# A change to a kernel

A Trainium2 kernel in raw Bass. Each change is traced through the code before it is run; then its result is given, and at the end why.

## The inputs

From the reference program:

~~~python
D_MODEL = 2048
BATCH = 1
SEQ = 256
DEPTH = 1
DEC_BATCH = 1
DEC_SEQ = 64
PAST_LEN = 512
CHUNK = 64
EPS = 1e-6
F_FLOOR = 1e-30
D_MIX = D_MODEL
SSD_WIDTH = D_MIX // 2
SSD_HEAD_DIM = 64
SSD_HEADS = SSD_WIDTH // SSD_HEAD_DIM
SSD_GROUPS = 2
SSD_STATE = 64
CONV_WIDTH = 4
CONV_CH = SSD_WIDTH + 2 * SSD_GROUPS * SSD_STATE
HG_WIDTH = D_MIX // 4
HG_HEADS = 4
HG_HEAD_DIM = HG_WIDTH // HG_HEADS
HG_KEY_DIM = 128
HG_KEY_WIDTH = HG_HEADS * HG_KEY_DIM
S5_WIDTH = D_MIX - SSD_WIDTH - HG_WIDTH
S5_GROUP_CH = 16
S5_GROUPS = S5_WIDTH // S5_GROUP_CH
S5_STATE = 64
S5_MIN_NEG = -1e-4
N_EGROUPS = 4
EXPERTS_PER_GROUP = 8
N_EXPERTS = N_EGROUPS * EXPERTS_PER_GROUP
EXPERT_TOPK = 2
D_EXPERT = D_MODEL // 8
IN_SIZES = (SSD_WIDTH, CONV_CH, SSD_HEADS, HG_KEY_WIDTH, HG_KEY_WIDTH, HG_WIDTH, HG_WIDTH, S5_WIDTH)
IN_COLS = sum(IN_SIZES)
F32 = jnp.float32
kernel_name = 'hybrid_ssd_hgrn2_s5_hmoe_stream_step'
~~~

The reference program's inputs, by name, type and shape:

~~~text
x_prompt: float32 [1, 256, 2048]
x_sample: float32 [1, 64, 2048]
c_prompt: float32 [1, 2048]
c_sample: float32 [1, 2048]
state_conv: float32 [1, 1, 3, 1280]
state_ssd: float32 [1, 1, 16, 64, 64]
state_hgrn: float32 [1, 1, 4, 128, 128]
state_s5_re: float32 [1, 1, 32, 64]
state_s5_im: float32 [1, 1, 32, 64]
w_ada: float32 [1, 2048, 12288]
b_ada: float32 [1, 12288]
g_mix: float32 [1, 2048]
g_ffn: float32 [1, 2048]
w_in: float32 [1, 2048, 4880]
conv_w: float32 [1, 4, 1280]
conv_b: float32 [1, 1280]
ssd_dt_bias: float32 [1, 16]
ssd_a_log: float32 [1, 16]
ssd_d: float32 [1, 16]
ssd_norm_g: float32 [1, 1024]
hgrn_lb_raw: float32 [1, 512]
hgrn_norm_g: float32 [1, 4, 128]
s5_lam_re: float32 [1, 32, 64]
s5_lam_im: float32 [1, 32, 64]
s5_log_dt: float32 [1, 32]
s5_b_re: float32 [1, 32, 64, 16]
s5_b_im: float32 [1, 32, 64, 16]
s5_c_re: float32 [1, 32, 16, 64]
s5_c_im: float32 [1, 32, 16, 64]
s5_d: float32 [1, 512]
s5_w_glu: float32 [1, 512, 512]
s5_b_glu: float32 [1, 512]
w_out: float32 [1, 2048, 2048]
w_router_group: float32 [1, 2048, 4]
b_router_group: float32 [1, 4]
w_router_expert: float32 [1, 2048, 32]
b_router_expert: float32 [1, 32]
w_exp_gate: float32 [1, 32, 2048, 256]
w_exp_up: float32 [1, 32, 2048, 256]
w_exp_down: float32 [1, 32, 256, 2048]
g_final: float32 [2048]
~~~

## The kernel

This version passes the check below. Parts that the changes do not touch are left out, as marked.

~~~python
from contextlib import ExitStack
import concourse.bass as bass
from concourse import mybir
F32 = mybir.dt.float32
I32 = mybir.dt.int32
ALU = mybir.AluOpType
ACT = mybir.ActivationFunctionType
AX = mybir.AxisListType
P = 128
D = 2048
KD = D // P
TP, TS = 256, 64
T = TP + TS
CH = 64
NCH = T // CH
STREAMS = ((0, TP), (TP, T))
NXBC = 10
PADP, PADS = 3, 3 + TP + 3
TPAD = T + 6
Z, HQ, HF, HI, HG, U = 0, 8, 12, 16, 20, 24
NPROJ = 28
NH = 16
CW = 256
RING = 4
NOWHERE = 4095
NE = 32
# ... lines 27 to 33 stand in the diff
IN_CHUNKS += [(COL_HG + CW * i, HQ + 2 * i) for i in range(8)]
AFTER_HG = len(IN_CHUNKS)
IN_CHUNKS += [(COL_DT, None)]
AT_XBC = len(IN_CHUNKS)
IN_CHUNKS += [(1024 + CW * i, 100 + 2 * i) for i in range(5)]
# ... lines 39 to 45 left out
def make_plan():
# ... lines 47 to 71 left out
    ssd = [("ssd_gamma", 0), None]
    for c in range(NCH):
        if c % 2 == 0:
            ssd += [("ssd_nat", c // 2)] + ([None] if c else [])
        ssd += [("ssd_decay", c), None, ("ssd_y", c), None]
    ssd += [("ssd_norm", 0)]
    convs = []
    for item in s5 + hg + ssd:
# ... lines 80 to 92 left out
        after = [i for i in range(at, len(plan)) if plan[i][0] in ("in", "ada", "out")]
# ... lines 94 to 136 left out
def build(nc, a, o):
    ctx = ExitStack()
    with ctx:
# ... lines 140 to 142 left out
        def S(name):
            if name not in sems:
                sems[name] = ctx.enter_context(nc.semaphore(name))
            return sems[name]
        psum = ctx.enter_context(nc.psum_tensor("psum", [P, 8, 512], F32))
        def bank(b, cols=512, part=P, lo=0):
            return psum[0:part, b, lo:lo + cols]
        xT = sb("xT", [P, KD, T])
        hT = sb("hT", [P, KD, T])
        slot = sb("slot", [P, RING, KD * CW])
        mem = sb("mem", [P, NPROJ * T + NXBC * TPAD + 7808])
        sq = sb("sq", [P, 2, 2 * T])
        rinv = sb("rinv", [P, T])
        ident = sb("ident", [P, P])
        ones = sb("ones", [P, P])
# ... lines 158 to 165 left out
        BDT = sb("BDT", [P, 2, 4, P])
# ... lines 167 to 169 left out
        ab1 = sb("ab1", [P, KD, 2])
# ... lines 171 to 173 left out
        proj = mem[:, 0:NPROJ * T].rearrange("p (n t) -> p n t", n=NPROJ)
# ... lines 175 to 212 left out
        hflat = hT[:, :, :].rearrange("p k t -> p (k t)")
# ... lines 214 to 218 left out
        gate_up = [slot[:, 2 * h:2 * h + 2, :].rearrange("p w (k n) -> p w k n", k=KD) for h in range(2)]
        dn = [flat[:, 4096 * h:4096 * h + 4096].rearrange("p (f n) -> p f n", f=2) for h in range(2)]
        hn = flat[:, 8192:8192 + 3 * D].rearrange("p (j d) -> p j d", j=3)
        xe = [flat[:, 8192 + 2048 * i:10240 + 2048 * i].rearrange("p (k t) -> p k t", k=KD) for i in range(2)]
# ... lines 223 to 229 left out
        wr = flat[:, 18684:18684 + KD * 36].rearrange("p (k e) -> p k e", k=KD)
# ... lines 231 to 233 left out
        A1, A2, Mk, rk, ge, am = (sq[:, 0, 96 * i:96 * i + 96].rearrange("p (j e) -> p j e", j=3) for i in range(6))
        at_rank = sq[:, 1, 0:384].rearrange("p (c r) -> p c r", c=6)
        tok_of = rows[:, 0:384].rearrange("p (c j h w i) -> p c j h w i", c=2, j=3, h=2, w=2)
        count_f, tok_f = rows[:, 384:448], rows[:, 448:454].rearrange("p (c j) -> p c j", c=2)
        sg = sq[:, 1, 0:256]
        asb = sq[:, 1, 256:512]
        aTT = sq[:, 0, 0:256].rearrange("p (f s) -> p f s", f=2)
        acc = flat[:, 0:KD * T].rearrange("p (k t) -> p k t", k=KD)
# ... lines 242 to 248 left out
        b_ada, g_mix, g_ffn = parT[:, 0:96], parT[:, 96:112], parT[:, 112:128]
        p2 = parT[:, P:2 * P]
        conv_w = p2[:, 0:40].rearrange("p (j i) -> p j i", j=4)
        conv_b, ssd_g, lb_raw, hg_g, s5_d, s5_bg = (p2[:, x:y] for x, y in
                                                    ((40, 50), (50, 58), (58, 62), (62, 66), (66, 70), (70, 74)))
        g_fin, lam_re, lam_im = p2[:, 74:90], p2[:, 90:106], p2[:, 106:122]
        p3 = parT[:, 2 * P:3 * P]
# ... lines 256 to 261 stand in the diff
            return PLACES[n][0]
        def landing(n):
            return PLACES[n][2]
        def slot_free(n):
            return PLACES[n][1]
        last_in = ("in", len(IN_CHUNKS) - 1, 1)
        def conv_cols(t, n):
            return slice(t, t + n) if t < TP else slice(PADS - 3 + t - TP, PADS - 3 + t - TP + n)
        class Steps:
            def __init__(self, eng, name):
                self.eng, self.name, self.n = eng, name, {}
            def __call__(self, ins, sem=None, wait=True):
# ... lines 274 to 276 left out
                if wait:
# ... lines 278 to 285 left out
        def _(sp):
# ... lines 287 to 289 left out
            def dst(s, w=CW):
                return slot[:, s, 0:KD * w].rearrange("p (k n) -> p k n", k=KD)
# ... lines 292 to 294 left out
            def load_first(n):
                col = IN_CHUNKS[n][0]
                sp.dma_start(w_first[n].rearrange("p (k n) -> p k n", k=KD), w_in[:, :, col:col + CW])                  .then_inc(S("w_landed3"), 16)
# ... lines 298 to 371 left out
            sp.dma_start(o["y_sample"][0], ynat[0:TS, 2, :]).then_inc(S("stores"), 16)
# ... lines 373 to 375 left out
        def _(pool):
# ... lines 377 to 419 left out
            pool.wait_ge(S("x_transposed"), 12)
            pool.dma_start(wglu, a["s5_w_glu"][0].rearrange("(k p) m -> p k m", p=P)).then_inc(S("wglu_loaded"), 16)
            for b in range(8):
# ... lines 423 to 426 left out
                if b == 0:
                    pool.wait_ge(S("squares_used"), 8)
# ... lines 429 to 451 left out
            pool.wait_ge(S("hg_S"), 2 * NCH)
# ... lines 453 to 460 left out
            def add_pieces(pieces):
                for item in pieces:
                    m = 4 * item[1] + item[2]
                    pool.wait_ge(S("bulk_evac"), GROUP[item] + 1)
                    g.tensor_tensor(xT[:, m, :], xT[:, m, :], sq[:, OUT_PIECES.index(item) % 2, 0:T], ALU.add)\
                        .then_inc(S("x_part"), 1)
# ... lines 467 to 469 left out
            for s_, name in ((0, "conv_p"), (3, "conv_s")):
                pool.dma_start(o[name][0, 0], cvst[s_:s_ + 3, :]).then_inc(S("cv_saved"), 16)
# ... lines 472 to 478 left out
            pool.wait_ge(S("ssd_done"), NCH)
# ... lines 480 to 486 left out
            pool.wait_ge(S("ssd_S"), NCH)
# ... lines 488 to 517 left out
        def _(act):
# ... lines 519 to 549 left out
            def squares(src, i, tag):
                if i >= 2:
                    act.wait_ge(S("squares_used"), NORM[tag] + i - 1)
                st(s.activation(sq[:, i % 2, :].rearrange("p (k t) -> p k t", k=2), src, ACT.Square), "squares")
# ... lines 554 to 558 left out
            def shift_prompt(sh, k, scaled):
                act.wait_ge(S("h_scaled"), scaled)
                s.activation(hT[:, k, 0:TP], hT[:, k, 0:TP], ACT.Identity, bias=seg(sh)[:, k, 0:1],
                             scale=ab1[:, k, 0:1]).then_inc(S("h_prompt"), 1)
            take_rows(0, 2)
            for i in range(8):
                act.wait_ge(S("x_transposed"), 12)
                squares(xT[:, 2 * i:2 * i + 2, :], i, "n1")
            take_rows(1, 4)
            act.wait_ge(S("mean_square"), 1)
# ... lines 569 to 586 left out
            for e, (n, q) in enumerate(EARLY):
                act.wait_ge(S("bulk_done"), 18 if e == 0 else 17 + e)
                s.activation(proj[:, IN_CHUNKS[n][1] + q, :], bank(EARLY_BANK[e], T), ACT.Copy).then_inc(S("bulk_evac"), 1)
            def evac_in(n, q):
# ... lines 591 to 595 left out
                elif tile >= 100:
                    i = tile - 100 + q
                    st(s.activation(xbcp[:, i, PADP:PADP + TP], src[:, 0:TP], ACT.Copy))
                    s.activation(xbcp[:, i, PADS:PADS + TS], src[:, TP:T], ACT.Copy).then_inc(S("bulk_evac"), 1)
                else:
                    s.activation(proj[:, tile + q, :], src, ACT.Copy).then_inc(S("bulk_evac"), 1)
# ... lines 602 to 607 left out
            def seg_evac(part):
                act.wait_ge(S("bulk_done"), ORDER["turn", part] + 1)
                s.activation(seg(part).rearrange("p (g b) s -> p b g s", g=4),
# ... lines 611 to 620 left out
            def s5_out(b):
                if b % 2:
                    act.wait_ge(S("s5_gelu_arg"), b // 2 + 1)
                    st(s.activation(sq[:, 1, 0:T], sq[:, 1, 0:T], ACT.Sigmoid), "s5_gelu_sig")
            def s5_glu():
                for m in range(4):
# ... lines 627 to 629 left out
                    st(s.activation(rinv[:, :], psum[:, 4 + m, 0:T], ACT.Sigmoid, bias=s5_bg[:, m:m + 1]), "glu_sig")
# ... lines 631 to 651 left out
            def hg_out(hp):
                gate = flat[:, (HG + 2 * hp) * T:(HG + 2 * hp + 2) * T]
                st(s.activation(gate, gate, ACT.Silu), "hg_gate")
                for h in range(2):
                    act.wait_ge(S("hg_o"), 2 * hp + 2)
                    st(s.activation(sq[:, 0, h * T:h * T + T], psum[:, 4 + h, 0:T], ACT.Square), "hg_sq")
                for h in range(2):
                    act.wait_ge(S("hg_var"), 2 * hp + h + 1)
                    st(s.activation(rinv[:, :], rinv[:, :], ACT.Sqrt), "hg_root")
# ... lines 661 to 665 left out
            def ssd_gamma():
                act.wait_ge(S("conv_out"), 5)
                for lo, n in ((0, TP), (TP, TS)):
# ... lines 669 to 672 left out
            def out_evac(n, q):
# ... lines 674 to 679 left out
                else:
                    if i >= 2:
                        act.wait_ge(S("x_part"), i - 1)
                for s_, (lo, hi) in enumerate(STREAMS):
# ... lines 684 to 691 stand in the diff
                    rows = slice(64 * g, 64 * g + 64)
                    st(s.activation(EB[rows, :], psum[rows, 4 + g, :], ACT.Exp), "ssd_EB")
# ... lines 694 to 703 stand in the diff
                kind = item[0]
                if kind == "in":
                    evac_in(item[1], item[2])
                elif kind == "ada":
# ... lines 708 to 727 left out
                    ssd_dt()
                elif kind == "ssd_gamma":
                    ssd_gamma()
                elif kind == "ssd_decay":
# ... lines 732 to 744 stand in the diff
            for g_ in range(12):
                j, kg = g_ // 4, g_ % 4
                n = P if j < 2 else TS
                act.wait_ge(S("hn_turned"), g_ + 1)
                s.activation(hn[0:n, j, :].rearrange("p (b k a) -> p b k a", b=16, k=KD)[:, :, 4 * kg:4 * kg + 4, :],
# ... lines 750 to 752 left out
            act.dma_start(h2_dram[0:TP].rearrange("(j p) d -> p j d", p=P), hn[:, 0:2, :]).then_inc(S("h2_stored"), 16)
            act.dma_start(h2_dram[TP:T], hn[0:TS, 2, :]).then_inc(S("h2_stored"), 16)
# ... lines 755 to 765 left out
            for j in range(3):
                n = P if j < 2 else TS
# ... lines 768 to 771 left out
            with act.If(act.value_load(spill[0:1, :], min_val=0, max_val=2 * T) > 0):
# ... lines 773 to 775 left out
                act.dma_start(combB, comb_dram.rearrange("e t -> (e t)").unsqueeze(0).broadcast_to([P, NE * T]))\
# ... lines 777 to 781 left out
            for i in range(8):
                act.wait_ge(S("x_final"), 1)
                squares(xT[:, 2 * i:2 * i + 2, :], i, "n3")
            act.wait_ge(S("mean_square"), 4)
            st(s.activation(rinv[:, :], rinv[:, :], ACT.Sqrt), "root")
        @block.tensor
        def _(pe):
            mm, tr = nc.tensor.matmul, nc.tensor.transpose
            pe.wait_ge(S("consts_a"), 2)
            pe.wait_ge(S("setup_act"), 1)
            for k in range(KD):
# ... lines 793 to 795 left out
            def sum_squares(b, count, tag):
                for i in range(count):
                    pe.wait_ge(S("squares"), NORM[tag] + i + 1)
                    for q in range(2):
                        last = mm(bank(b, T), ones[:, :], sq[:, i % 2, q * T:q * T + T],
                                  start=(i == 0 and q == 0), stop=(i == count - 1 and q == 1))
                    last.then_inc(S("squares_used"), 1)
            def ada_mm(s_, lo, width, h, first, last):
                w = slot[:, s_, :].rearrange("p (k n) -> p k n", k=8)
                for kk in range(8):
                    c = kk % 4
                    done = mm(psum[32 * c:32 * c + width, 2, :], cT[:, 8 * h + kk, lo:lo + width], w[:, kk, :],
                              start=(first and kk < 4), stop=(last and kk >= 4))
# ... lines 809 to 836 left out
            for g in range(12):
                j, kg = g // 4, g % 4
                n = P if j < 2 else TS
                if g >= 4:
                    pe.wait_ge(S("x_transposed"), g - 3)
# ... lines 842 to 989 left out
            def hg_kd(hp):
                pe.wait_ge(S("hg_kd"), hp + 1)
                pe.wait_ge(S("hg_vn"), hp + 1)
                for h in range(2):
                    for q in range(3):
                        n = P if q < 2 else TS
                        last = tr(bank(6 + h, P, n, lo=q * P), hE[:, h * T + q * P:h * T + q * P + n], ident[:, :])
                    last.then_inc(S("hg_kd_turned"), 1)
            def hg_state(hp):
                pe.wait_ge(S("hg_kdn"), hp + 1)
                for c in range(NCH):
                    half = slice(CH * (c % 2), CH * (c % 2) + CH)
                    if c >= 2:
                        pe.wait_ge(S("hg_S"), NCH * hp + c - 1)
                    for h in range(2):
                        last = mm(bank(6 + c % 2, P, lo=h * P), kdn[half, h, c // 2, :], vn[half, h, c // 2, :],
                                  start=True, stop=True)
                    last.then_inc(S("hg_dS"), 1)
            def hg_out(hp):
                pe.wait_ge(S("hg_S"), NCH * (hp + 1))
                pe.wait_ge(S("hg_sc_used"), 7 * (hp + 1))
                for parity in range(2):
                    for h in range(2):
                        for c in range(parity, NCH, 2):
                            half = slice(CH * parity, CH * parity + CH)
                            out = bank(4 + h, CH, lo=c * CH)
                            pair = (h * 3 + c // 2) * CH
                            last = mm(out, vn[half, h, c // 2, :], hAT[half, pair:pair + CH], start=True, stop=(c == 0))
                            if c:
                                sl = c - 1 if c < 4 else 4
                                last = mm(out, hS[:, sl, 2 * hp + h, :], hq_[:, h * T + c * CH:h * T + c * CH + CH],
# ... lines 1021 to 1023 left out
                for h in range(2):
                    pe.wait_ge(S("hg_sq"), 2 * hp + h + 1)
                    mm(bank(6 + h, T), ones[:, :], sq[:, 0, h * T:h * T + T], start=True, stop=True)\
                        .then_inc(S("hg_ss"), 1)
            def ssd_gamma():
# ... lines 1029 to 1031 left out
                for q in range(3):
                    n = P if q < 2 else TS
# ... lines 1034 to 1040 left out
            def ssd_nat(q):
                n = P if q < 2 else TS
# ... lines 1043 to 1046 left out
                else:
                    pe.wait_ge(S("ssd_done"), 2 * q)
                cols = conv_cols(q * P, n)
                for i in range(8):
                    tr(bank(4 + i // 4, P, n, lo=(i % 4) * P), xbcp[:, i, cols], ident[:, :])
                tr(bank(6, P, n, lo=0), xbcp[:, 8, cols], ident[:, :])
                for g in range(2):
                    rows = slice(64 * g, 64 * g + 64)
                    for c in range(2 * q, min(2 * q + 2, NCH)):
                        c2 = c % 2
                        last = mm(psum[CH * c2:CH * c2 + CH, 6 + g, P:P + CH],
                                  xbcp[rows, 8, conv_cols(c * CH, CH)], xbcp[rows, 9, conv_cols(c * CH, CH)],
                                  start=True, stop=True)
                last.then_inc(S("ssd_nat"), 1)
            def ssd_decay(c):
                pe.wait_ge(S("ssd_diag"), c + 1)
                pe.wait_ge(S("ssd_nat_taken"), c // 2 + 1)
# ... lines 1064 to 1069 stand in the diff
                for g in range(2):
                    rows = slice(64 * g, 64 * g + 64)
                    last = mm(psum[rows, 7, :], bn[half, 64 * g:64 * g + 64], vd[half, 512 * g:512 * g + 512],
                              start=True, stop=True)
                last.then_inc(S("ssd_dS"), 1)
# ... lines 1075 to 1079 left out
                for h in range(NH):
                    last = mm(head_out(h), v_[half, h * 64:h * 64 + 64], W[half, h * CH:h * CH + CH],
                              start=(h < 2), stop=(c == 0 and h >= NH - 2), skip_group_check=True)
                if c:
                    sl = c - 1 if c < 4 else 4
                    for h in range(NH):
                        last = mm(head_out(h), aS[:, sl, (h % 8) * 64:(h % 8) * 64 + 64], ctil[:, h * CH:h * CH + CH],
                                  start=False, stop=(h >= NH - 2), skip_group_check=True)
                last.then_inc(S("ssd_y"), 1)
            for item in PLAN:
# ... lines 1090 to 1119 left out
                    ssd_gamma()
                elif kind == "ssd_nat":
                    ssd_nat(item[1])
                elif kind == "ssd_decay":
                    ssd_decay(item[1])
# ... lines 1125 to 1131 stand in the diff
                pe.wait_ge(S(f"w_landed{ring_slot(r)}"), landing(r))
                w = slot[:, ring_slot(r), :].rearrange("p (k n) -> p k n", k=8)
                for q in range(4):
                    m = 4 * n + q
                    if m >= 4:
                        pe.wait_ge(S("x_mixed"), 2 * (m - 3))
                    for k in range(8):
                        if m == 0:
# ... lines 1140 to 1146 stand in the diff
                pe.wait_ge(S("h_prompt"), KD + k + 1)
                pe.wait_ge(S("h_sample"), KD + k + 1)
                last = mm(bank(0, T, 36), wr[:, k, :], hT[:, k, :], start=(k == 0), stop=(k == KD - 1))
            last.then_inc(S("logits"), 1)
            pe.wait_ge(S("logits_taken"), 1)
            for j, n in tiles:
                mm(bank(1, 36, n, lo=36 * j), rinv[0:36, j * P:j * P + n], ident[0:36, 0:36], start=True, stop=False)
                last = mm(bank(1, 36, n, lo=36 * j), ones[0:1, 0:n], brow, start=False, stop=True)
            last.then_inc(S("logits"), 1)
            for g in range(12):
                j, kg = g // 4, g % 4
                n = P if j < 2 else TS
# ... lines 1159 to 1161 left out
                for q in range(4):
                    last = tr(bank(4 + g % 4, P, n, lo=q * P), hT[:, 4 * kg + q, j * P:j * P + n], ident[:, :])
# ... lines 1164 to 1166 left out
            for j in range(3):
                n = P if j < 2 else TS
                for jj in range(j + 1):
                    last = mm(bank(3, NE, n, lo=NE * j), tri[:, 0:n] if jj == j else ones[:, 0:n], Mk[:, jj, :],
# ... lines 1171 to 1173 left out
            for h in range(2):
                for c in range(2):
                    for j in range(3):
                        n = P if j < 2 else TS
                        last = mm(psum[CAP * h:CAP * h + CAP, 3, 128:160], at_rank[0:n, 3 * c + j, :],
# ... lines 1179 to 1182 left out
            mm(bank(3, 3), ones[:, :], rt[:, 496:499], start=True, stop=True).then_inc(S("rank"), 1)
# ... lines 1184 to 1190 left out
            def hidden(i):
# ... lines 1192 to 1194 left out
                for k in range(KD):
                    if k % 8 == 0:
                        pe.wait_ge(S(f"gu_landed{k // 8}"), 64 * (i + 1))
                    for h in range(2):
                        rows_ = slice(CAP * h, CAP * h + CAP)
                        last = mm(psum[rows_, 0, :].rearrange("p (w n) -> p w n", w=2), xe[i % 2][:, k, rows_],
                                  gate_up[h][:, :, k, :], start=(k == 0), stop=(k == KD - 1))
# ... lines 1202 to 1210 left out
            def expert_down(i):
                pe.wait_ge(S("dn_landed"), 32 * (i + 1))
                pe.wait_ge(S("actT_ready"), i + 1)
                for n in range(4):
                    if i and n % 2 == 0:
                        pe.wait_ge(S("y_right" if n else "y_left"), i)
                    for f in range(2):
                        for h in range(2):
                            rows_ = slice(CAP * h, CAP * h + CAP)
# ... lines 1220 to 1247 left out
            with pe.If(pe.value_load(spill[0:1, :], min_val=0, max_val=2 * T) > 0):
                pe.wait_ge(S("m_added"), 12)
                for j in range(3):
                    n = P if j < 2 else TS
# ... lines 1252 to 1255 left out
                w0, w1 = (slot[:, j, :].rearrange("p (k n) -> p k n", k=KD) for j in range(2))
                w2 = slot[:, 2, :].rearrange("p (k n) -> p k n", k=2)
                with pe.Fori(1, NE + 1) as e:
                    pe.wait_ge(S("fb_landed"), 48 * e)
                    pe.wait_ge(S("fb_added"), 4 * e - 3)
                    for b, w in ((0, w0), (2, w1)):
                        for f in range(2):
                            for k in range(KD):
                                last = mm(bank(b + f, T), w[:, k, f * P:(f + 1) * P], hT[:, k, :],
                                          start=(k == 0), stop=(k == KD - 1))
                    last.then_inc(S("fb_hidden"), 1)
                    pe.wait_ge(S("fb_act"), e)
                    for g in range(4):
                        pe.wait_ge(S("fb_added"), 4 * e + (g - 3))
                        for m in range(4 * g, 4 * g + 4):
                            for f in range(2):
                                last = mm(bank(4 + m % 4, T), w2[:, f, m * P:(m + 1) * P], act_[:, f * T:f * T + T],
# ... lines 1273 to 1276 left out
            sum_squares(3, 8, "n3")
            for g in range(12):
                j, kg = g // 4, g % 4
                pe.wait_ge(S("y_ready"), 4 * kg + 4 if j == 0 else KD)
                n = P if j < 2 else TS
                if g >= 4:
                    pe.wait_ge(S("y_rows"), g - 3)
                for q in range(4):
                    last = tr(bank(4 + g % 4, P, n, lo=q * P), xT[:, 4 * kg + q, j * P:j * P + n], ident[:, :])
                last.then_inc(S("y_turned"), 1)
        @block.vector
        def _(dve):
            v = nc.vector
            st = Steps(dve, "dve_step")
            tt, ts, stt = v.tensor_tensor, v.tensor_scalar, v.scalar_tensor_tensor
# ... lines 1292 to 1295 left out
            st(v.tensor_copy(cT[:, :, 6:8], bank(3, 32, lo=384).rearrange("p (k c) -> p k c", k=KD)), "setup_taken")
            for g in range(12):
                j, kg = g // 4, g % 4
                n = P if j < 2 else TS
                dve.wait_ge(S("x_turned"), g + 1)
                st(v.tensor_copy(xT[:, 4 * kg:4 * kg + 4, j * P:j * P + n],
                                 bank(4 + g % 4, 4 * n).rearrange("p (q t) -> p q t", q=4)), "x_transposed", wait=False)
            dve.wait_ge(S("par_loaded"), 16 * 17)
            dve.wait_ge(S("consts_a"), 2)
            for lo, n in ((0, 16), (32, 8)):
                last = v.tensor_copy(prow[lo:lo + n, 2, :].rearrange("p (g q) -> p g q", g=2),
                                     bc(ldrow[lo:lo + n, :].unsqueeze(2), [n, 2, 64]))
                st(last, "setup_taken" if lo else None)
            dve.wait_ge(S("setup_turned"), 2)
            st(v.tensor_copy(parT[:, 0:250], bank(3, 250)))
            st(v.tensor_copy(parT[:, 256:352], bank(3, 96, lo=256)), "setup_taken")
            def mean_square(b, width):
                st(ts(rinv[:, :], bank(b, T), 1.0 / width, EPS, MUL, ADD), "mean_square")
# ... lines 1314 to 1329 stand in the diff
            def first_take(i):
                tiles = slice(KD * (1 - i % 2) + 4 * (i // 2), KD * (1 - i % 2) + 4 * (i // 2) + 4)
                dve.wait_ge(S("mod_turned"), i + 1)
                tt(modT[:, tiles, :], bank(0, 8, lo=8 * i).rearrange("p (q c) -> p q c", c=2),
                   bc(b_ada[:, tiles].unsqueeze(2), [P, 4, 2]), ADD).then_inc(S("mod_ready"), 1)
                dve.wait_ge(S("mod_ready"), i + 1)
            def first_scale(gg):
                ks = slice(4 * gg, 4 * gg + 4)
                first_take(2 * gg)
                st(ts(ab1[:, ks, :], seg(1)[:, ks, :], 1.0, None, ADD))
                st(tt(ab1[:, ks, :], ab1[:, ks, :], bc(g_mix[:, ks].unsqueeze(2), [P, 4, 2]), MUL))
            def first_shift(gg):
                first_take(2 * gg + 1)
                for k in range(4 * gg, 4 * gg + 4):
                    shift_sample(0, k)
            first_scale(0)
# ... lines 1346 to 1352 stand in the diff
            st(ts(lr, lam_re, -1e-4, None, ALU.min))
            dve.wait_ge(S("setup_act"), 2)
            st(tt(ex, lr, dt_, MUL), "setup_dve")
            st(tt(th, lam_im, dt_, MUL))
            magic = 12582912.0
            st(ts(k_, th, 0.15915494309189535, magic, MUL, ADD))
            st(ts(k_, k_, magic, None, SUB))
# ... lines 1360 to 1363 left out
            st(ts(wr_, t1, pi, -pi, ALU.min, ALU.max))
            st(stt(t2, wr_, -1.0, wr_, MUL, ALU.max))
            st(ts(wc, t2, -1.0, 1.5707963267948966, MUL, ADD), "setup_dve")
# ... lines 1367 to 1374 left out
            st(ts(nr, aR, -1.0, None, ADD))
# ... lines 1376 to 1388 left out
            for w in range(2):
                b0, b1 = (BR, BI) if w == 0 else (BI, BR)
                for g in range(2):
                    rows_ = slice(64 * g, 64 * g + 64)
                    crb, cib = (bc(x[rows_, :].unsqueeze(2), [64, 16, 16]) for x in (cr, ci))
# ... lines 1394 to 1396 left out
            for w in range(2):
                for g in range(2):
                    last = st(ts(cpad[:, w, :, g, :], CR[:, w], small[:, g:g + 1], 1.0 if w == 0 else -1.0, MUL, MUL),
# ... lines 1400 to 1402 left out
            st(ts(e_, e_, 1.0, None, ADD))
# ... lines 1404 to 1406 left out
            st(ts(omlb, lb, -1.0, 1.0, MUL, ADD))
            first_scale(3)
            first_shift(3)
            def s5_matrices():
                dve.wait_ge(S("setup_turned"), 3)
                for w in range(2):
                    st(v.tensor_copy(BDT[:, w], bank(4 + w).rearrange("p (u n) -> p u n", u=4)))
# ... lines 1414 to 1420 left out
            def seg_take(part):
                dve.wait_ge(S("bulk_evac"), GROUP["turn", part] + 1)
                tt(seg(part), seg(part), bc(b_ada[:, KD * part:KD * part + KD].unsqueeze(2), [P, KD, 2]), ADD)\
                    .then_inc(S("mod_ready"), 1)
            def s5_in(b):
# ... lines 1426 to 1437 left out
                for i in range(2):
                    n = 2 * b + i
                    for lo, hi in STREAMS:
                        for src, dst, x0 in ((yr, br, x0re), (yi, bi, x0im)):
# ... lines 1442 to 1444 left out
                            st(last, wait=False)
# ... lines 1446 to 1512 left out
            def hg_level(hp, lv):
# ... lines 1514 to 1520 left out
                st(tt(e3[:, :, later], b3[:, :, later], ref, SUB), wait=False)
# ... lines 1522 to 1524 left out
                st(tt(hb3(hq_, m)[:, :, later], hb3(q_, m)[:, :, later], e3[:, :, later], MUL), wait=False)
# ... lines 1526 to 1542 left out
            def hg_state(hp):
                for c in range(NCH):
                    dve.wait_ge(S("hg_dS"), NCH * hp + c + 1)
# ... lines 1546 to 1589 left out
            def ssd_conv(i):
# ... lines 1591 to 1593 left out
                for j in (3, 2, 1, 0):
                    for n in (2 * i, 2 * i + 1):
                        for lo, hi in STREAMS:
# ... lines 1597 to 1603 left out
                            st(ins, "conv_out" if last and j == 0 else None, wait=bool(last))
            def ssd_gamma():
# ... lines 1606 to 1608 left out
                for s_, c0 in ((0, PADP + TP - 3), (1, PADS + TS - 3)):
                    st(v.tensor_copy(cvout[:, :, 3 * s_:3 * s_ + 3], xbcp[:, :, c0:c0 + 3]), "cv_new" if s_ else None)
# ... lines 1611 to 1617 left out
            def ssd_nat(q):
                n = P if q < 2 else TS
# ... lines 1620 to 1622 left out
                st(tt(v_[0:n, :].rearrange("p (h n) -> p h n", h=NH),
                      psum[0:n, 4:6, :].rearrange("p b n -> p (b n)").rearrange("p (h n) -> p h n", h=NH),
                      bc(bnat[0:n, q, 1, :].unsqueeze(2), [n, NH, 64]), MUL), "ssd_nat_taken")
                st(v.tensor_copy(bn[0:n, :], bank(6, P, n)))
                st(tt(gtm[0:n, :].rearrange("p (g t) -> p g t", g=2), psum[0:n, 6:8, P:P + CH],
                      bc(causal[0:n, :].unsqueeze(1), [n, 2, CH]), MUL))
            def ssd_diag(c):
                cols = slice(c * CH, c * CH + CH)
                st(tt(dg[0:NH, :].rearrange("p (h t) -> p h t", h=NH),
                      bc(dtw[0][:, cols].unsqueeze(1), [NH, NH, CH]),
                      bc(ident[0:NH, 0:NH].unsqueeze(2), [NH, NH, CH]), MUL), "ssd_diag")
            def ssd_decay(c):
                half = slice(CH * (c % 2), CH * (c % 2) + CH)
                cols = slice(c * CH, c * CH + CH)
# ... lines 1637 to 1644 left out
                st(tt(w3, bB, bc(bnat[half, q, 0, :].unsqueeze(2), [CH, NH, CH]), SUB), "ssd_diff")
                st(ts(W[half, :], W[half, :], 0.0, None, ALU.min), "ssd_diff")
                dve.wait_ge(S("ssd_exp"), 2 * c + 1)
                st(tt(vd[half, :].rearrange("p (h n) -> p h n", h=NH), v_[half, :].rearrange("p (h n) -> p h n", h=NH),
                      bc(dl.unsqueeze(2), [CH, NH, 64]), MUL), "ssd_vd")
                dve.wait_ge(S("ssd_EB"), 2 * c + 2)
                e3 = EB.rearrange("p (j t) -> p j t", j=8)
                for g in range(2):
                    rows = slice(64 * g, 64 * g + 64)
                    st(tt(ctil[rows, 512 * g:512 * g + 512].rearrange("p (j t) -> p j t", j=8), e3[rows],
                          bc(xbcp[rows, 9, conv_cols(c * CH, CH)].unsqueeze(1), [64, 8, CH]), MUL))
                dve.wait_ge(S("ssd_exp"), 2 * c + 2)
                for g in range(2):
                    st(tt(W[half, 512 * g:512 * g + 512].rearrange("p (h t) -> p h t", h=8),
                          W[half, 512 * g:512 * g + 512].rearrange("p (h t) -> p h t", h=8),
                          bc(gtm[half, g * CH:g * CH + CH].unsqueeze(1), [CH, 8, CH]), MUL), "ssd_W" if g else None)
            def ssd_y(c):
                cols = slice(c * CH, c * CH + CH)
# ... lines 1663 to 1668 left out
                else:
                    if c == 4:
                        dve.wait_ge(S("ssd_in_loaded"), 32)
                    st(tt(aS[:, into, :].rearrange("p (j n) -> p j n", j=8),
                          aS[:, frm, :].rearrange("p (j n) -> p j n", j=8),
                          bc(e3[:, :, CH - 1:CH], [P, 8, 64]), MUL))
# ... lines 1675 to 1677 left out
                st(tt(y3, xbcp[:, 0:8, conv_cols(c * CH, CH)], bc(ssd_D.unsqueeze(2), [P, 8, CH]), MUL))
                if c + 1 < NCH:
                    ssd_diag(c + 1)
                dve.wait_ge(S("ssd_y"), c + 1)
                st(tt(ytmp, ytmp, bank(3), ADD))
# ... lines 1683 to 1690 stand in the diff
            for item in ACT_PLAN:
                kind = item[0]
                if kind == "turn":
                    seg_take(item[1])
# ... lines 1695 to 1722 left out
                elif kind == "ssd_decay":
                    ssd_decay(item[1])
                elif kind == "ssd_y":
                    ssd_y(item[1])
# ... lines 1727 to 1745 stand in the diff
            dve.wait_ge(S("logits"), 1)
            st(v.tensor_copy(rinv[0:36, :], bank(0, T, 36)), "logits_taken")
            dve.wait_ge(S("logits"), 2)
            st(v.tensor_copy(lg[:, 0:2, :], bank(1, 72).rearrange("p (j e) -> p j e", j=2)), wait=False)
            st(v.tensor_copy(lg[0:TS, 2, :], bank(1, 36, TS, lo=72)))
            G = lg[:, :, 0:4]
            ex4 = rt[:, 16:28].rearrange("p (j e) -> p j e", j=3)
            m3 = rt[:, 0:3].unsqueeze(2)
            st(v.tensor_reduce(m3, G, AX.X, ALU.max))
            st(tt(ex4, G, bc(m3, [P, 3, 4]), SUB))
            def first_max(dst, src, mx, n, tmp, idx):
                c = bc(small[:, 16:16 + n].unsqueeze(1), [P, 3, n])
                st(tt(dst, src, bc(mx, [P, 3, n]), ALU.is_equal))
                st(tt(tmp, dst, c, MUL))
                st(v.tensor_reduce(idx, tmp, AX.X, ALU.min))
                st(tt(dst, c, bc(idx, [P, 3, n]), ALU.is_equal))
            f3 = lambda off, n: rt[:, off:off + 3 * n].rearrange("p (j e) -> p j e", j=3)
            idx = rt[:, 4:7].unsqueeze(2)
# ... lines 1764 to 1766 left out
            for g in range(4):
                st(tt(le4[:, :, 8 * g:8 * g + 8], lg[:, :, 4 + 8 * g:12 + 8 * g], bc(oh4[:, :, g:g + 1], [P, 3, 8]), MUL))
# ... lines 1769 to 1772 left out
            v1, v2 = rt[:, 8:11].unsqueeze(2), rt[:, 12:15].unsqueeze(2)
# ... lines 1774 to 1780 left out
            st(tt(rt[:, 240:243].unsqueeze(2), v2, v1, SUB), "rt_expo")
            for g in range(4):
                for A_, oh_ in ((A1, oh1), (A2, oh2)):
                    st(tt(A_[:, :, 8 * g:8 * g + 8], oh_, bc(oh4[:, :, g:g + 1], [P, 3, 8]), MUL))
# ... lines 1785 to 1791 left out
            st(ts(tok_f[:, 1, :], tok_f[:, 0, :], float(T), None, ADD))
            for c, A_ in enumerate((A1, A2)):
                for w in range(2):
                    st(tt(tok_of[:, c, :, :, w, :], A_.rearrange("p j (i h) -> p j h i", h=2),
                          bc(tok_f[:, c * w, :].unsqueeze(2).unsqueeze(3), [P, 3, 2, NPAIR]), MUL))
# ... lines 1797 to 1800 left out
            for c, A_ in enumerate((A1, A2)):
                st(tt(am, A_, rk, MUL))
                st(v.tensor_reduce(at[:, 3 * c:3 * c + 3].unsqueeze(2), am, AX.X, ADD))
            st(tt(at_rank, bc(count_f.unsqueeze(1), [P, 6, CAP]), bc(at.unsqueeze(2), [P, 6, CAP]), ALU.is_equal), "routed")
            st(ts(over, at, float(CAP), None, ALU.is_ge))
# ... lines 1806 to 1808 left out
            st(ts(row, found, 0.0, float(NOWHERE + 1), ALU.is_equal, MUL))
            st(tt(row, row, found, ADD))
            st(ts(row, row, -1.0, None, ADD))
            st(v.tensor_copy(slot_rows, row), "routed")
            st(v.memset(rt[:, 471:472], 0.0), "routed")
            st(ts(keep, over, -1.0, 1.0, MUL, ADD))
            st(ts(sl_, tok_f.rearrange("p c j -> p (c j)"), -1.0, None, ADD))
# ... lines 1816 to 1866 left out
            for g in range(12):
# ... lines 1868 to 1870 left out
                for q in range(4):
                    k = 4 * kg + q
                    cols = slice(j * P, j * P + n)
                    st(stt(xT[:, k, cols], bank(6 + g % 2, n, lo=q * n), seg(5)[:, k, j // 2:j // 2 + 1],
                           xT[:, k, cols], MUL, ADD), "m_added" if q == 3 else None, wait=False)
            dve.wait_ge(S("m_added"), 12)
            dve.wait_ge(S("dve_step"), st.n["dve_step"])
            with dve.If(dve.value_load(spill[0:1, :], min_val=0, max_val=2 * T) > 0):
# ... lines 1879 to 1886 left out
                with dve.Fori(1, NE + 1) as e:
                    dve.wait_ge(S("fb_silu"), e)
                    cb = combB[:, bass.ds((e - 1) * T, T)]
                    tt(s3, s3, bc(cb.unsqueeze(1), [P, 2, T]), MUL).then_inc(S("fb_weighted"), 1)
# ... lines 1891 to 1903 left out
            dve.wait_ge(S("squares_used"), NORM["n3"] + 8)
            mean_square(3, D)
            invert(("root", 4))
            for k in range(KD):
                st(stt(xT[:, k, :], xT[:, k, :], g_fin[:, k:k + 1], rinv[:, :], MUL, MUL), "y_ready", wait=False)
            for g in range(12):
# ... lines 1910 to 1912 left out
                st(v.tensor_copy(ynat[0:n, j, kg * 512:kg * 512 + 512], bank(4 + g % 4, 512, n)), "y_rows", wait=False)
# ... lines 1914 to 1937 left out
~~~

## The check

Each version is built for the chip and then run in the instruction-level simulator with its race detector on. The run must end, and the outputs must be finite and agree with the reference within bounds. A version can fail by a data race, a semaphore race, a deadlock, NaN or inf, wrong values, a read of memory that it has not written, or a refusal by the build. The simulator fills memory that was never written with NaN and refuses most reads of bytes that still belong to an earlier tile.

## Change 1, to the kernel above

~~~diff
--- before.py
+++ after.py
@@ -27,7 +27,7 @@
 CAP = 64
 NPAIR = NE // 2
 COL_HG, COL_DT = 2320, 2304
-NORM = {"n1": 0, "ssd": 8, "n2": 12, "n3": 20}
+NORM = {"n1": 0, "ssd": 8, "n2": 13, "n3": 21}
 LEVELS = (0, 32, 16, 8, 4, 2, 1)
 EPS = 1e-6
 IN_CHUNKS = [(4368, U), (4624, U + 2), (0, Z)]
@@ -256,6 +256,7 @@
         log_dt, ssd_D, x0re, x0im = p3[:, 0:16], p3[:, 32:40], p3[:, 64:80], p3[:, 80:96]
         def seg(i):
             return modT[:, KD * i:KD * (i + 1), :]
+        sum_sq = BDT[:, :, :, :].rearrange("p w u n -> p (w u n)")[:, 0:2 * T]
         def bc(ap, shape):
             return ap.broadcast_to(shape)
         def ring_slot(n):
@@ -684,8 +685,14 @@
                     last = s.activation(sq[:, i % 2, lo:hi], psum[:, GROUP["out", n, q] % 2, lo:hi], ACT.Identity,
                                         scale=seg(2)[:, 4 * n + q, s_:s_ + 1])
                 last.then_inc(S("bulk_evac"), 1)
+            def chunk_squares(c):
+                cols = slice(c * CH, c * CH + CH)
+                act.wait_ge(S("ssd_done"), c + 1)
+                st(s.activation(hT[:, 0:8, cols], proj[:, 0:8, cols], ACT.Square), "squares")
             def ssd_decay(c):
                 half = slice(CH * (c % 2), CH * (c % 2) + CH)
+                if c:
+                    chunk_squares(c - 1)
                 act.wait_ge(S("ssd_diff"), 2 * c + 1)
                 st(s.activation(small[half, 64:80], small[half, 64:80], ACT.Exp), "ssd_exp")
                 for g in range(2):
@@ -694,10 +701,7 @@
                 act.wait_ge(S("ssd_diff"), 2 * c + 2)
                 st(s.activation(W[half, :], W[half, :], ACT.Exp), "ssd_exp")
             def ssd_norm():
-                act.wait_ge(S("ssd_done"), NCH)
-                act.wait_ge(S("x_part"), 16)
-                for i in range(4):
-                    squares(proj[:, 2 * i:2 * i + 2, :], i, "ssd")
+                chunk_squares(NCH - 1)
                 act.wait_ge(S("mean_square"), 2)
                 st(s.activation(rinv[:, :], rinv[:, :], ACT.Sqrt), "root")
             for item in ACT_PLAN:
@@ -732,13 +736,14 @@
                     ssd_decay(item[1])
                 elif kind == "ssd_norm":
                     ssd_norm()
+            act.wait_ge(S("x_part"), 16)
             for i in range(8):
                 act.wait_ge(S("x_mixed"), 4 * (i + 1))
                 squares(xT[:, 2 * i:2 * i + 2, :], i, "n2")
             act.wait_ge(S("mean_square"), 3)
             st(s.activation(rinv[:, :], rinv[:, :], ACT.Sqrt), "root")
             for k in range(KD):
-                shift_prompt(3, k, 4 + k // 4 + 1)
+                shift_prompt(3, k, 4 + (1, 2, 3, 3, 4, 5, 6)[k if k < 4 else 3 + k // 4])
             act.wait_ge(S("rt_expo"), 1)
             st(s.activation(rt[:, 16:28], rt[:, 16:28], ACT.Exp))
             st(s.activation(rt[:, 240:243], rt[:, 240:243], ACT.Exp), "rt_exp")
@@ -1064,6 +1069,11 @@
                 for g in range(2):
                     last = mm(bank(4 + g), ones[0:NH, :], dg[0:NH, 512 * g:512 * g + 512], start=True, stop=True)
                 last.then_inc(S("ssd_b"), 1)
+                if c == NCH - 1:
+                    pe.wait_ge(S("squares"), NORM["ssd"] + 4)
+                    for k in range(8):
+                        last = mm(bank(2, TP), ones[:, :], hT[:, k, 0:TP], start=(k == 0), stop=(k == 7))
+                    last.then_inc(S("squares_used"), 4)
             def ssd_y(c):
                 half = slice(CH * (c % 2), CH * (c % 2) + CH)
                 pe.wait_ge(S("ssd_vd"), c + 1)
@@ -1125,7 +1135,10 @@
                 elif kind == "ssd_y":
                     ssd_y(item[1])
                 elif kind == "ssd_norm":
-                    sum_squares(3, 4, "ssd")
+                    pe.wait_ge(S("squares"), NORM["ssd"] + 5)
+                    for k in range(8):
+                        last = mm(bank(2, TS, lo=TP), ones[:, :], hT[:, k, TP:T], start=(k == 0), stop=(k == 7))
+                    last.then_inc(S("squares_used"), 1)
             pe.wait_ge(S("bulk_evac"), ALL_GROUPS)
             for n in range(4):
                 r = len(CHUNKS) + n
@@ -1140,7 +1153,13 @@
                             pe.wait_ge(S("merged"), k + 1)
                         last = mm(bank(4 + m % 4, T), w[:, k, q * P:(q + 1) * P], mixed[k], start=(k == 0), stop=(k == 7))
                     last.then_inc(S("out_done"), 1)
-            sum_squares(3, 8, "n2")
+            pe.wait_ge(S("squares_used"), NORM["n2"] + 7)
+            for q in range(2):
+                mm(bank(3, T), ones[:, :], sum_sq[:, q * T:q * T + T], start=(q == 0), stop=False)
+            pe.wait_ge(S("squares"), NORM["n2"] + 8)
+            for q in range(2):
+                last = mm(bank(3, T), ones[:, :], sq[:, 1, q * T:q * T + T], start=False, stop=(q == 1))
+            last.then_inc(S("squares_used"), 1)
             pe.wait_ge(S("router_loaded"), 64)
             tiles = [(j, P if j < 2 else TS) for j in range(3)]
             for k in range(KD):
@@ -1314,16 +1333,8 @@
             def invert(sem):
                 dve.wait_ge(S(sem[0]), sem[1])
                 st(v.reciprocal(rinv[:, :], rinv[:, :]))
-            def scale_x():
-                dve.wait_ge(S("x_transposed"), 12)
-                for k in range(0, KD, 4):
-                    st(tt(hT[:, k:k + 4, :], xT[:, k:k + 4, :], bc(rinv[:, :].unsqueeze(1), [P, 4, T]), MUL),
-                       "h_scaled")
-            def modulate(g, sc):
-                for s_ in range(2):
-                    st(ts(ab1[:, :, s_], seg(sc)[:, :, s_], 1.0, None, ADD))
-                    st(tt(ab1[:, :, s_], ab1[:, :, s_], g, MUL))
-                scale_x()
+            def scale_x(k, n):
+                st(tt(hT[:, k:k + n, :], xT[:, k:k + n, :], bc(rinv[:, :].unsqueeze(1), [P, n, T]), MUL), "h_scaled")
             def shift_sample(sh, k):
                 st(ts(hT[:, k, TP:T], hT[:, k, TP:T], ab1[:, k, 1:2], seg(sh)[:, k, 1:2], MUL, ADD),
                    "h_sample", wait=False)
@@ -1346,7 +1357,9 @@
             dve.wait_ge(S("squares_used"), 8)
             mean_square(3, D)
             invert(("root", 1))
-            scale_x()
+            dve.wait_ge(S("x_transposed"), 12)
+            for k in range(0, KD, 4):
+                scale_x(k, 4)
             first_shift(0)
             cos_, sin_, dt_, ex, mag, th, wr_, wc, k_, lr, aR, aI, den, nr, cr, ci, t1, t2 = \
                 (sm[:, i, :] for i in range(18))
@@ -1683,8 +1696,8 @@
                 dve.wait_ge(S("z_silu"), 1)
                 st(tt(proj[:, 0:8, cols], proj[:, 0:8, cols], y3, MUL), "ssd_done")
             def ssd_norm():
-                dve.wait_ge(S("squares_used"), NORM["ssd"] + 4)
-                mean_square(3, 1024)
+                dve.wait_ge(S("squares_used"), NORM["ssd"] + 5)
+                mean_square(2, 1024)
                 invert(("root", 2))
                 for i in range(8):
                     st(stt(proj[:, i, :], proj[:, i, :], ssd_g[:, i:i + 1], rinv[:, :], MUL, MUL), "merged", wait=False)
@@ -1727,19 +1740,31 @@
                 elif kind == "ssd_norm":
                     ssd_norm()
             dve.wait_ge(S("mod_ready"), 12)
+            for s_ in range(2):
+                st(ts(ab1[:, :, s_], seg(4)[:, :, s_], 1.0, None, ADD))
+                st(tt(ab1[:, :, s_], ab1[:, :, s_], g_ffn, MUL))
             dve.wait_ge(S("x_part"), 16)
             for m in range(KD):
                 dve.wait_ge(S("out_done"), m + 1)
                 for s_, (lo, hi) in enumerate(STREAMS):
                     st(stt(xT[:, m, lo:hi], bank(4 + m % 4, T)[:, lo:hi], seg(2)[:, m, s_:s_ + 1],
                            xT[:, m, lo:hi], MUL, ADD), "x_mixed", wait=False)
+                if m % 2 and m > 1:
+                    i = m // 2 - 1
+                    dve.wait_ge(S("squares"), NORM["n2"] + i + 1)
+                    if i == 0:
+                        st(v.tensor_copy(sum_sq, sq[:, 0, :]), "squares_used", wait=False)
+                    else:
+                        dve.wait_ge(S("squares_used"), NORM["n2"] + i)
+                        st(tt(sum_sq, sum_sq, sq[:, i % 2, :], ADD), "squares_used", wait=False)
             dve.wait_ge(S("x_mixed"), 32)
             dve.wait_ge(S("squares_used"), NORM["n2"] + 8)
             mean_square(3, D)
             invert(("root", 3))
-            modulate(g_ffn, 4)
-            for k in range(KD):
-                shift_sample(3, k)
+            for k, n in ((0, 1), (1, 1), (2, 2), (4, 4), (8, 4), (12, 4)):
+                scale_x(k, n)
+                for kk in range(k, k + n):
+                    shift_sample(3, kk)
             lg = rt[:, 400:508].rearrange("p (j e) -> p j e", j=3)
             states_stored(dve)
             st(v.memset(rt, 0.0))
~~~

### Trace

1. Hunks in order.
- `NORM` moves n2 to 13 and n3 to 21.
- `sum_sq` is a new name for the first 640 of BDT's 1024 columns.
- ACT gains `chunk_squares(c)`, writing hT[:, 0:8, cols], called in `ssd_decay` and `ssd_norm`. The old squares through sq go.
- ACT's `x_part` wait moves to just before the n2 squares.
- `shift_prompt` gets new `h_scaled` counts.
- PE sums hT columns 0:256 into bank 2 inside `ssd_decay(4)` (+4 on `squares_used`), and columns 256:320 in `ssd_norm` (+1).
- PE's n2 sum becomes two pairs of matmuls in bank 3, over sum_sq and sq[:, 1].
- DVE: `scale_x(k, n)` replaces the loop, `modulate` is inlined earlier, `ssd_norm` reads bank 2, and seven square tiles are added into sum_sq.

2. Semaphore totals. `squares`: n1 gives 8. `chunk_squares` runs for c = 0..3 inside `ssd_decay(1..4)` and for c = 4 in `ssd_norm`, giving 13, which is NORM["n2"]. n2 adds 8, giving 21, which is NORM["n3"]. `squares_used`: 8, then +4 = 12, +1 = 13, then seven DVE increments = 20 and one from PE = 21. The two counters agree with the table.

3. Does the wait in `chunk_squares` close a cycle? For c = 1, ACT waits `ssd_done` >= 1 before the first Exp of chunk 1. DVE produces it in `ssd_y(0)`, which waits `ssd_y` >= 1 from PE. PE's `ssd_y(0)` precedes `ssd_decay(1)`. DVE reaches `ssd_diff` for chunk 1 only after `ssd_y(0)` in its own order, so ACT blocks on nothing that follows. DVE also waits `z_silu`; its producer is not in the printed `ssd_decay` or `ssd_norm`, and the line is left out. The last trip: PE in `ssd_decay(4)` waits `squares` >= 12, which is `chunk_squares(3)`, needing `ssd_done` >= 4. DVE's `ssd_y(3)` needs PE's `ssd_y(3)`, already issued. No cycle shows.

4. Coverage of the hT reads. PE reads hT[:, k, 0:256] after four squares of 64 columns: 0:64, 64:128, 128:192, 192:256. In `ssd_norm` it waits 13 and reads 256:320. Every column is written before it is read. The value is the square of gated proj, complete per chunk because `ssd_done` is attached to the multiply by y3.

5. Is hT free during ssd? Its role as the in-projection operand ends with the last in-projection chunk. hflat views the same 5120 columns, and the ssd buffers' placements, lines 214 to 218 among others, are left out. `chunk_squares` writes hflat 0:2560. No printed line puts W, vd, ctil or aS there, so no fault can be shown.

6. Bank 2. The first group has start at k = 0 and stop at k = 7 on columns 0:256. The second starts on 256:320 in the same bank. By the Trainium skill's PSUM page, `first_mm` clears bits over the bank but leaves the data, and the first group no longer accumulates. DVE reads all 320 columns after `squares_used` >= 13, so both sums survive. y is in bank 3, ssd_b in 4 and 5, nat in 4 to 7, dS in 7, out pieces in 0 and 1. The printed user of bank 2 is `ada_mm`. Whether an ada group could still be open at `ssd_decay(4)` depends on `make_plan`, whose lines are left out. seg(2) at least must exist before any out piece is scaled.

7. The +4 increment. The skill's overview says compute semaphores increment by 1, while `then_inc(S("squares_used"), 4)` sits on a matmul. The printed passing lines show no compute increment above 1. That wording does not describe a refusal, and no waiter wants 9, 10 or 11 at this point. It stays a small build risk.

8. sq ownership after the moved wait. The old `x_part` wait protected sq from Pool's `add_pieces`. ssd squares no longer touch sq, and `act.wait_ge(S("x_part"), 16)` now stands before the first n2 write. Closed there.

9. n2 ring by hand. i = 0 writes sq 0 after `x_mixed` >= 4 (m = 0, 1); `squares` = 14. DVE at m = 3 waits 14, copies, `squares_used` = 14. ACT i = 1 writes sq 1 freely. At i = 2 it waits 13 + 1 = 14, so sq 0 was copied. DVE at m = 5 (i = 1) waits `squares` >= 15 and its own copy at 14, then adds: 15. Middle, i = 4: ACT waits 16, DVE's i = 2 add of sq 0. Last: DVE at m = 15 has i = 6, waits `squares` >= 20 and `squares_used` >= 19, adds, reaching 20. ACT i = 7 waits 19, the i = 5 add of sq 1. PE waits 20, reads sum_sq, then waits 21 and reads sq 1. All eight tiles are counted once.

10. Deadlock in that ring? DVE at m = 3 needs square 0, which needs `x_mixed` of m = 0 and 1 only. At m = 15 it needs square 6, needing m = 13 and the i = 4 add at m = 11. Of this ring's semaphores, PE's out matmuls wait only on earlier `x_mixed`. Free.

11. Can different increments meet one `squares_used` wait? DVE increments only after it waited 13 in `ssd_norm`, and PE's last only after it waited 20. `wait=False` keeps the Steps helper from a wait on this shared counter. Ordered.

12. sum_sq. BDT is its own tensor, filled in `s5_matrices` and read by s5 matmuls whose results DVE consumed before hg and ssd. The copy therefore follows those reads. PE's two reads are ahead of its final increment, since matmuls complete in program order. DVE operands are all SBUF from partition 0.

13. Scaling. Calls give `h_scaled` 5..10 for k = 0, 1, 2-3, 4-7, 8-11, 12-15. The table gives 4 + 1, 2, 3, 3, then indices 4, 5, 6 yielding 4, 5, 6. They match. ab1 is written after `mod_ready` >= 12 and before any of these; its earlier readers in the first norm lie far upstream of the `ssd_done` chain. The lost `x_transposed` wait was met long before.

14. Weighing. Counters, ring, scaling and order all close. The riskiest access is ACT's write into hT during ssd, with PE's bank 2 next; the printed closing line for the latter's read is `dve.wait_ge(S("squares_used"), NORM["ssd"] + 5)`. What remains is unseen aliasing and plan order. A pass is forecast.

Verdict before the run: it passes the check (chance of passing: 70 in 100).

### Result

The version passed the check. It also gave the right result on a Trainium2 chip.

## Why change 1 passed

A near version failed with a data race:

~~~text
RaceCondition: Single-core race (core 0)
READ(BDT) without proper synchronization with prior op WRITE(BDT) which is DVE instruction #701, but this READ is only synchronized with DVE instructions through #700.
Prior Instruction I-8087 : DVE TensorCopy wait:S[squares]>=14 out=[dt.float32@BDT_set:[[1024, 128], [1, 640]]] in=[dt.float32@sq_set:[[1280, 128], [1, 640]]]  update:S[squares_used]++1
Current Instruction I-8096 : DVE TensorTensor wait:S[squares]>=15 out=[dt.float32@BDT_set:[[1024, 128], [1, 640]]] in=[dt.float32@BDT_set:[[1024, 128], [1, 640]], dt.float32@sq_set+640:[[1280, 128], [1, 640]]] op=AluOpType.add  update:S[squares_used]++1
~~~

From that version to this one:

~~~diff
--- before.py
+++ after.py
@@ -1754,7 +1754,8 @@
                     dve.wait_ge(S("squares"), NORM["n2"] + i + 1)
                     if i == 0:
-                        st(v.tensor_copy(sum_sq, sq[:, 0, :]), "squares_used")
+                        st(v.tensor_copy(sum_sq, sq[:, 0, :]), "squares_used", wait=False)
                     else:
-                        st(tt(sum_sq, sum_sq, sq[:, i % 2, :], ADD), "squares_used")
+                        dve.wait_ge(S("squares_used"), NORM["n2"] + i)
+                        st(tt(sum_sq, sum_sq, sq[:, i % 2, :], ADD), "squares_used", wait=False)
             dve.wait_ge(S("x_mixed"), 32)
             dve.wait_ge(S("squares_used"), NORM["n2"] + 8)
~~~

The fragile place is DVE's running sum, where each add reads `sum_sq`, which the copy or the previous add wrote, with the four `x_mixed` instructions of two `m` in between. The Trainium skill's VectorE page states the rule: queue order and the pipeline flush do not make a same-engine read-after-write safe; a wait on a semaphore does. The page also says that one intervening DVE op removed the staleness measured on trn2, and here four intervene, but the race detector still demands the wait.

The passing lines supply it: `dve.wait_ge(S("squares_used"), NORM["n2"] + i)`. At i = 1 this is 14, the value the copy's increment produces from 13. At i = 6 it is 19, which the i = 5 add produces. PE's wait for `NORM["n2"] + 7` = 20 covers the last add.

The near version lacked that wait and left `wait` at its default. Its message names the pair: I-8087, the copy (DVE #701), writes BDT. I-8096, the add, reads it, waits only on `squares>=15`, and is ordered only through #700. ACT's square supplies that 15 and does not depend on the copy finishing.

Likely the helper did wait, but on DVE's own count of its increments, a number the shared `squares_used` had passed because PE increments it too; the helper's body is left out. `wait=False` drops that wait and the explicit line uses the absolute value. No chip run of the near version is shown.

The trace in hindsight. Step 9 decided it: DVE at i = 1 waits "its own copy at 14". Step 11 then rightly notes that `wait=False` avoids a helper wait on a shared counter. Neither step says that DVE's queue order would not suffice for the race detector, and step 14 calls the hT write the riskiest access instead.

Step 6 is false in "The printed user of bank 2 is `ada_mm`": the later fallback loop, `for b, w in ((0, w0), (2, w1))` with `bank(b + f, T)`, writes bank 2 as well.

Steps 5, 6 and 12 leaned on left-out lines: hflat placements, the plan's ada order, and the s5 readers of BDT. The passing run settles those for this build, and step 7's +4 increment; the chip run gave the right result.

To carry over. When a VectorE accumulation reads what an earlier VectorE instruction wrote, even with others in between, check that a wait or an explicit drain covers that write, and that a wait's value is counted with every other engine's increments of the same semaphore.
